# A change to a kernel

A Trainium2 kernel in raw Bass. Each change is traced through the code before it is run; then its result is given, and at the end why.

## The inputs

From the reference program:

~~~python
D_MODEL = 1024
BATCH = 1
SEQ = 256
DEPTH = 2
A_HEAD_DIM = 64
A_HEADS = D_MODEL // A_HEAD_DIM
DILATED_PAIRS = ((128, 1), (512, 4), (2048, 16))
DBLK = 128
MLA_HEADS = D_MODEL // 64
Q_RANK = 3 * D_MODEL // 8
KV_RANK = D_MODEL // 4
NOPE_DIM = 64
ROPE_DIM = 32
QK_DIM = NOPE_DIM + ROPE_DIM
V_DIM = 64
QBLK = 128
ROPE_THETA = 10000.0
N_EXPERTS = 64
N_GROUPS = 8
TOPK_GROUPS = 4
TOP_K = 6
EXPERT_DIM = D_MODEL // 4
SHARED_DIM = D_MODEL // 4
ROUTED_SCALE = 2.5
EXPERT_BLOCK = 256
NORM_EPS = 1e-6
kernel_name = 'yoco_dilated_mla_moe_adaln_block'
_drawn_inputs = setup_inputs
def setup_inputs(seed: int = 0) -> dict:
    key = jax.random.key(seed)
    ks = jax.random.split(key, 40)
    ctr = [0]
    def nxt():
        ctr[0] += 1
        return ks[ctr[0] - 1]
    f32 = jnp.float32
    D = D_MODEL
    n_a, n_b = _layer_split()
    def w(shape, fan_in, scale=1.0):
        return jax.random.normal(nxt(), shape, f32) * (scale * fan_in ** -0.5)
    def gain(shape):
        return 1.0 + 0.05 * jax.random.normal(nxt(), shape, f32)
    def small(shape, s):
        return s * jax.random.normal(nxt(), shape, f32)
    x = jax.random.normal(nxt(), (BATCH, SEQ, D), f32)
    c = jax.random.normal(nxt(), (BATCH, D), f32)
    pos = (jnp.arange(SEQ, dtype=jnp.int32)[None, :]
           + jax.random.randint(nxt(), (BATCH, 1), 0, 64, dtype=jnp.int32))
    return {
        'x': x, 'c': c, 'pos': pos,
        'ada_w': w((DEPTH, D, 6 * D), D, 0.5),
        'ada_b': small((DEPTH, 6 * D), 0.05),
        'norm1_g': gain((DEPTH, D)),
        'norm2_g': gain((DEPTH, D)),
        'a_w_qkv': w((n_a, D, 3 * A_HEADS * A_HEAD_DIM), D),
        'a_q_norm': gain((n_a, A_HEAD_DIM)),
        'a_k_norm': gain((n_a, A_HEAD_DIM)),
        'a_w_o': w((n_a, A_HEADS * A_HEAD_DIM, D), A_HEADS * A_HEAD_DIM),
        'kv_ada_w': w((D, 2 * D), D, 0.5),
        'kv_ada_b': small((2 * D,), 0.05),
        'kv_norm_g': gain((D,)),
        'kv_w_down': w((D, KV_RANK + ROPE_DIM), D),
        'kv_latent_norm': gain((KV_RANK,)),
        'kv_w_uk': w((KV_RANK, MLA_HEADS * NOPE_DIM), KV_RANK),
        'kv_w_uv': w((KV_RANK, MLA_HEADS * V_DIM), KV_RANK),
        'kv_k_norm': gain((QK_DIM,)),
        'b_w_dq': w((n_b, D, Q_RANK), D),
        'b_q_latent_norm': gain((n_b, Q_RANK)),
        'b_w_uq': w((n_b, Q_RANK, MLA_HEADS * QK_DIM), Q_RANK),
        'b_q_norm': gain((n_b, QK_DIM)),
        'b_w_o': w((n_b, MLA_HEADS * V_DIM, D), MLA_HEADS * V_DIM),
        'moe_w_router': w((DEPTH, D, N_EXPERTS), D),
        'moe_router_bias': small((DEPTH, N_EXPERTS), 0.01),
        'moe_w_gate_up': w((DEPTH, N_EXPERTS, D, 2 * EXPERT_DIM), D),
        'moe_w_down': w((DEPTH, N_EXPERTS, EXPERT_DIM, D), EXPERT_DIM),
        'moe_shared_gate_up': w((DEPTH, D, 2 * SHARED_DIM), D),
        'moe_shared_down': w((DEPTH, SHARED_DIM, D), SHARED_DIM),
    }
def setup_inputs(seed=0):
    import zlib
    import numpy as np
    out = dict(_drawn_inputs(seed))
    spreads = {}
    factors = {'kv_norm_g': 4.284,
     'kv_latent_norm': 3.358,
     'kv_k_norm': 5.584,
     'b_q_latent_norm': 4.97,
     'b_q_norm': 7.57}
    for name, (base, spread) in spreads.items():
        noise = np.random.default_rng([zlib.crc32(name.encode()), seed]).standard_normal(out[name].shape)
        drawn = base * np.exp(spread * noise) if base else spread * noise
        out[name] = __import__('jax').numpy.asarray(drawn.astype(out[name].dtype))
    for name, factor in factors.items():
        out[name] = (out[name] * factor).astype(out[name].dtype)
    return out
~~~

## The kernel

This version passes the check below. Parts that the changes do not touch are left out, as marked.

~~~python
from contextlib import ExitStack
import numpy as np
import concourse.bass as bass
from concourse import mybir
P = 128
F32 = mybir.dt.float32
F32R = mybir.dt.float32r
I32 = mybir.dt.int32
ALU = mybir.AluOpType
ACT = mybir.ActivationFunctionType
AX_X = mybir.AxisListType.X
N = 256
NT = N // P
D = 1024
KT = D // P
H = 16
# ... lines 17 to 19 left out
ROPE = 32
QK = HD + ROPE
# ... lines 22 to 25 left out
TOPK = 6
FE = 256
ROUTED_SCALE = 2.5
# ... lines 29 to 38 stand in the diff
XG_SLOT = 3
CH = 2048
# ... lines 41 to 53 stand in the diff
NROWS = _at
NROWS_B = NROWS - P
def constants():
    c = np.zeros((P, NCONST), np.float32)
    q = np.arange(P)[:, None]
    k = np.arange(P)[None, :]
    def put(name, value):
        c[:, CO[name][0]:CO[name][1]] = value
    put("ident", q == k)
    put("tri", q < k)
    put("ones", 1.0)
    dist = np.concatenate([q - k, q + P - k, q - k], axis=1)
    seen = (dist <= 128).astype(np.int64) + (dist % 4 == 0) + (dist % 16 == 0)
    put("logcount", np.where((dist >= 0) & (seen > 0), np.log(np.maximum(seen, 1)), MASKED))
    put("causal", np.where(dist >= 0, 0.0, MASKED))
    put("slot1", np.arange(1, C + 1)[None, :])
# ... lines 70 to 76 stand in the diff
def build(nc: bass.Bass, t: dict, out: bass.AP):
    with ExitStack() as ctx:
        sems = {}
        def sem(name):
            if name not in sems:
                sems[name] = ctx.enter_context(nc.semaphore(name))
            return sems[name]
        def sb(name, shape, dt=F32, scope=ctx):
            return scope.enter_context(nc.sbuf_tensor(name, shape, dt))
        bank = [ctx.enter_context(nc.psum_tensor(f"bank{i}", [P, 512], F32)) for i in range(8)]
        x = sb("x", [P, NT, D])
        xn = sb("xn", [P, NT, D])
        hT = sb("hT", [P, KT, N])
        gate = sb("gate", [P, 2, D])
        ring = sb("ring", [P, RING, CH])
        w_gu_0 = [sb(f"w_gu_0{u}", [P, KT, 2 * FE]) for u in range(2)]
        w_dn_0 = [sb(f"w_dn_0{u}", [P, FE // P, D]) for u in range(2)]
        w_dn_1 = [xn, hT[:, :, :].rearrange("p (f a) n -> p f (a n)", f=FE // P)]
        w_router = sb("w_router", [P, 2, KT, E])
        cst = sb("cst", [P, NCONST])
        vcol = sb("vcol", [P, NROWS])
        bias_row = sb("bias_row", [P, 2, E])
        ropeg = sb("ropeg", [P, 2, ROPE])
# ... lines 100 to 106 stand in the diff
        small = sb("small", [P, 64])
        eps_c = cst[:, CO["eps"][0]:CO["eps"][1]]
        def const(name, rows=P):
            return cst[0:rows, CO[name][0]:CO[name][1]]
        def col(name, i=0, n=1, rows=P):
            return vcol[0:rows, VR[name][0] + i:VR[name][0] + i + n]
        with ExitStack() as early:
            rows_a = sb("rows_a", [P, P], scope=early)
            rows_b = sb("rows_b", [P, P], scope=early)
            diag = sb("diag", [P, KT, P], scope=early)
            pos_k = sb("pos_k", [P, N], I32, scope=early)
            pos_kf = sb("pos_kf", [P, N], scope=early)
        with ExitStack() as att:
            qT = sb("qT", [P, H, N], scope=att)
            kT = sb("kT", [P, H, N], scope=att)
            v_sb = sb("v_sb", [P, NT, D], scope=att)
            negrel = sb("negrel", [P, SC], scope=att)
            smax = sb("smax", [P, H, NT], scope=att)
# ... lines 125 to 130 stand in the diff
                ssq = sb("ssq", [P, 8, 8], scope=first)
                srt = sb("srt", [P, 8, 8], scope=first)
                srs = sb("srs", [P, 8, 8], scope=first)
# ... lines 134 to 137 left out
            with ExitStack() as second:
                q_sb = sb("q_sb", [P, NT, H, QK], scope=second)
                k_sb = sb("k_sb", [P, NT, H, QK], scope=second)
# ... lines 141 to 159 left out
        with ExitStack() as moe:
# ... lines 161 to 190 left out
            onehot = sb("onehot", [E, 5, OVER], scope=moe)
            tab_f = sb("tab_f", [1, OVER + 1], scope=moe)
            tab_i = sb("tab_i", [1, OVER + 2], I32, scope=moe)
            w_gu_1 = [sb(f"w_gu_1{u}", [P, KT, 2 * FE], scope=moe) for u in range(2)]
        w_gu, w_dn = [w_gu_0, w_gu_1], [w_dn_0, w_dn_1]
        xg = [ring[:, XG_SLOT + b, :].rearrange("p (k c) -> p k c", k=KT) for b in range(2)]
        junk = sb("junk", [P, D])
        def interleaved(h, j):
            return h[:, j // 2, :, :].rearrange("t k (c q) -> t c q k", c=KT)[:, 4 * (j % 2):4 * (j % 2) + 4, :, :]
        def in_order(ps):
# ... lines 201 to 207 stand in the diff
                    src = src.rearrange("l (k p) -> (l k) p", p=P)
                else:
                    src = src.rearrange("(k p) -> k p", p=P)
                tile, off = (rows_a, 0) if r0 < P else (rows_b, P)
                loads.append((tile[r0 - off:r1 - off, :], src))
            for name, n, reps in (("a_q_norm", HD, 2), ("a_k_norm", HD, 2), ("b_q_norm", QK, 1), ("kv_k_norm", QK, 1)):
                src = t[name] if len(t[name].shape) == 2 else t[name].rearrange("(a n) -> a n", a=1)
                r = VR[name][0] - P
                for rep in range(reps):
                    loads.append((rows_b[r:r + 1, rep * n:rep * n + n], src))
            return loads
        ROWS_IN = 16 * len(rows_loads())
        chunks = []
        def chunk(name, src, k, n):
# ... lines 222 to 243 stand in the diff
                chunk(("kvd", 1, 0), kvd[:, :, 0:KVR], KT, KVR)
                chunk(("kvd", 1, 1), kvd[:, :, KVR:KVR + ROPE], KT, ROPE)
                dq = by_rows(t["b_w_dq"][0])
                chunk(("dq", 1, 0), dq[:, :, 0:256], KT, 256)
                chunk(("dq", 1, 1), dq[:, :, 256:QR], KT, QR - 256)
                chunk(("uk", 1, 0), by_rows(t["kv_w_uk"]), 2, D)
# ... lines 250 to 255 stand in the diff
            sgu = by_rows(t["moe_shared_gate_up"][l])
            for j in range(2):
                chunk(("sgu", l, j), sgu[:, :, j * 256:(j + 1) * 256], KT, 256)
            chunk(("sdn", l, 0), by_rows(t["moe_shared_down"][l]), 2, D)
        number = {c[0]: i for i, c in enumerate(chunks)}
        def slot(name):
            i = number[name]
            _, _, k, n = chunks[i]
            return ring[:, i % RING, 0:k * n].rearrange("p (k n) -> p k n", k=k)
        def link(eng, ins):
            s = sem("chain_" + eng[0])
            eng[1] += 1
            ins.then_inc(s, 1)
            eng[2].wait_ge(s, eng[1])
        block = ctx.enter_context(nc.Block())
        @block.sync
        def _(sp):
            def load_chunks(names):
                for name in names:
                    i = number[name]
                    _, src, k, n = chunks[i]
                    if i >= RING:
                        sp.wait_ge(sem("chunk_used"), i - RING + 1)
                    sp.dma_start(slot(name), src).then_inc(sem(f"chunk_in{i % RING}"), 16)
            def pair_loads(l, i, which, e0, e1, last_user):
# ... lines 281 to 286 left out
                if which == 1 and last_user is None:
                    sp.wait_ge(sem("chunk_used"), number[("sgu", l, 1)] + 1)
# ... lines 289 to 299 left out
            for l in range(2):
# ... lines 301 to 304 left out
                else:
                    sp.wait_ge(sem("x_new"), 2)
# ... lines 307 to 309 left out
                if l == 0:
                    ahead = order[done:done + RING]
                sp.wait_ge(sem("x_new"), 2 * l + 1)
# ... lines 313 to 317 left out
                trips = sp.value_load(tab_i[0:1, OVER:OVER + 1], min_val=E // 2, max_val=ITEMS // 2)
# ... lines 319 to 322 left out
                with sp.If(trips > E // 2):
                    overflow(E // 2, 0, E // 2 - 2)
                with sp.If(trips > E // 2 + 1):
# ... lines 326 to 334 stand in the diff
            sp.wait_ge(sem("stored"), 16)
        @block.tensor
        def _(pe):
            def use(name):
                i = number[name]
                pe.wait_ge(sem(f"chunk_in{i % RING}"), 16 * (i // RING + 1))
                return slot(name)
            def used(ins):
                ins.then_inc(sem("chunk_used"), 1)
            def mm(o, a, b, first, last):
# ... lines 345 to 351 stand in the diff
                        for ti in range(NT):
# ... lines 353 to 382 stand in the diff
                    for half in range(2):
                        b = bank[half]
                        mm(b[:, :], const("ones"), diag[:, 4 * half:4 * half + 4, :].rearrange("p k n -> p (k n)"), True, True)\
                            .then_inc(sem("gate_ps"), 1)
                    pe.wait_ge(sem("gate_sb"), 2 * (2 * l + g) + 2)
            def attention(l, q_of, k_of):
                heads, pairs = H * l, H // 2 * l
# ... lines 390 to 403 left out
                def values(g):
# ... lines 405 to 407 left out
                    for q, c, ti in ((0, 0, 0), (1, 1, 0), (1, 2, 1)):
                        for u, h in enumerate((2 * g, 2 * g + 1)):
                            last = mm(bank[6][u * HD:(u + 1) * HD, q * P:(q + 1) * P], v_sb[:, ti, h * HD:(h + 1) * HD],
                                      pT_sb[:, h % 4, c * P:(c + 1) * P], c < 2, c != 1)
                    last.then_inc(sem("o_ps"), 1)
# ... lines 413 to 423 stand in the diff
                    if g >= 3:
                        values(g - 3)
                gates(l)
                pe.wait_ge(sem("o_sb"), pairs + H // 2)
                for c in range(4):
                    w = use(("wo", l, c))
                    for ti in range(NT):
                        for k in range(KT):
                            last = mm(bank[4 + c][:, ti * N:(ti + 1) * N], hT[:, k, ti * P:(ti + 1) * P], w[:, k, :],
                                      k == 0, k == KT - 1)
                    used(last)
            def experts(l):
# ... lines 436 to 457 left out
                mm(bank[4][:, E:2 * E], const("tri"), chosen[:, 1, :], False, True).then_inc(sem("ranks"), 1)
# ... lines 459 to 466 left out
                mm(bank[5][0:1, 8:9], flag[:, 3:4], const("ones")[0:E, 0:1], True, True).then_inc(sem("places"), 1)
# ... lines 468 to 497 left out
                def gate_up(p, which, turn, halves, buf, side):
                    pe.wait_ge(sem(f"xg_ready{l}"), halves)
# ... lines 500 to 573 left out
                with pe.If(trips > E // 2):
                    with pe.Fori(E // 2, trips) as p:
                        turn = p - E // 2 + E // 4 + 1
                        gate_up(p, 0, turn, p + 2, 0, 0)
                        scatter(p + 1, False)
                        middle(p)
                        gather_pair(turn + 1)
# ... lines 581 to 596 stand in the diff
                    pe.wait_ge(sem("qkT_sb"), c - 1)
                for b2 in range(2):
                    for ti in range(NT):
                        last = tr(bank[4 + c % 2][:, b2 * N + ti * P:b2 * N + (ti + 1) * P],
                                  qkn[:, c % 3, ti * N + b2 * P:ti * N + (b2 + 1) * P])
                last.then_inc(sem("qkT_ps"), 1)
            for c in range(12):
                w = use(("qkv", 0, c))
                if c >= 4:
                    pe.wait_ge(sem("qkv_sb"), c - 3)
                for ti in range(NT):
                    for k in range(KT):
# ... lines 609 to 615 stand in the diff
            pe.wait_ge(sem("qkT_sb"), 8)
            pair = lambda tt: (lambda h: tt[HD * (h % 2):HD * (h % 2) + HD, h // 2, :])
            attention(0, pair(qT), pair(kT))
            norm_transposes(1)
            experts(0)
            norm_transposes(2)
            for i, (name, b, n) in enumerate(((("kvd", 1, 0), 4, KVR), (("kvd", 1, 1), 5, ROPE), (("dq", 1, 0), 6, 256),
                                              (("dq", 1, 1), 7, QR - 256))):
                w = use(name)
                src = hkvT if name[0] == "kvd" else hT
# ... lines 626 to 679 left out
            norm_transposes(3)
            experts(1)
        @block.scalar
        def _(act):
            A = ["act", 0, act]
            def after(name):
# ... lines 686 to 696 stand in the diff
                act.dma_start(bias_row[:, l, :], t["moe_router_bias"][l:l + 1, :].broadcast_to([P, E])).then_inc(sem("small_in"), 16)
            act.dma_start(ropeg[:, 0, :], t["b_q_norm"][0:1, HD:QK].broadcast_to([P, ROPE])).then_inc(sem("small_in"), 16)
            act.dma_start(ropeg[:, 1, :], t["kv_k_norm"].rearrange("(a n) -> a n", a=1)[:, HD:QK].broadcast_to([P, ROPE]))\
# ... lines 700 to 710 stand in the diff
                        act.wait_ge(sem("x_new"), 2)
# ... lines 712 to 730 stand in the diff
                        for kk in range(2):
                            k = 2 * j + kk
                            last = nc.scalar.activation(dst[:, k, :], bank[j][:, kk * N:(kk + 1) * N], ACT.Identity,
                                                        bias=mod[:, s0 + k:s0 + k + 1], scale=amp[:, a, k:k + 1])
# ... lines 735 to 745 stand in the diff
                                act.wait_ge(sem("pT_ps"), heads + h - 3)
                            for ti, (c0, c1) in enumerate(((0, P), (P, SC))):
                                last = nc.scalar.activation(p_sb[:, h % 4, c0:c1], s_sb[:, h % 4, c0:c1], ACT.Exp,
                                                            bias=nmax[:, h, ti:ti + 1], accum_out=lsum[:, h, ti:ti + 1])
                            last.then_inc(sem("p_ready"), 1)
                    if 2 <= g < H // 2 + 2:
                        if g >= 4:
                            act.wait_ge(sem("o_ps"), pairs + g - 3)
                        for h in (2 * g - 4, 2 * g - 3):
                            act.wait_ge(sem("pT_ps"), heads + h + 1)
                            copy(pT_sb[:, h % 4, :], bank[4 + h % 2][:, 0:SC]).then_inc(sem("pT_sb"), 1)
                    if g >= 3:
                        act.wait_ge(sem("o_ps"), pairs + g - 2)
                        copy(hT[:, g - 3, :], bank[6][:, 0:N]).then_inc(sem("o_sb"), 1)
                gates(l)
            def experts(l):
# ... lines 762 to 764 left out
                for j in range(4):
                    act.wait_ge(sem("h_ps"), 4 * l + j + 1)
                    copy(interleaved(h_hi, j), in_order(bank[j])).then_inc(sem("h_act"), 1)
# ... lines 768 to 780 left out
                def silu(p):
                    act.wait_ge(sem(f"gu_done{l}"), 2 * p + 2)
                    nc.scalar.activation(sg[:, :], bank[5][:, 0:FE], ACT.Silu).then_inc(sem(f"silu_done{l}"), 1)
# ... lines 784 to 792 left out
                trips = act.value_load(tab_i[0:1, OVER:OVER + 1], min_val=E // 2, max_val=ITEMS // 2)
# ... lines 794 to 798 left out
                        y_high(p)
                with act.If(trips > E // 2):
                    with act.Fori(E // 2, trips) as p:
# ... lines 802 to 819 stand in the diff
                        .then_inc(sem("srt"), 1)
                if 2 <= c < 10:
                    b = c - 2
                    act.wait_ge(sem("qkT_ps"), b + 1)
                    src = bank[4 + b % 2][:, :]
                    if b < 4:
                        copy(qT[:, 2 * b:2 * b + 2, :].rearrange("p k n -> p (k n)"), src, scale=qk_gain[:, 0:1])\
                            .then_inc(sem("qkT_sb"), 1)
                    else:
                        copy(kT[:, 2 * b - 8:2 * b - 6, :].rearrange("p k n -> p (k n)"), src).then_inc(sem("qkT_sb"), 1)
# ... lines 830 to 853 left out
            for kk in range(3):
                last = copy(lat_qT[:, kk, :], bank[1 + kk // 2][:, (kk % 2) * N:(kk % 2 + 1) * N],
                            scale=col("b_q_latent_norm", kk))
# ... lines 857 to 866 left out
            def qk_root(n):
                act.wait_ge(sem("qk_ss"), n + 1)
                r = slice(0, 32) if n == 0 else slice(8 * n - 8, 8 * n)
                nc.scalar.activation(hs_row(3 if n == 0 else 2)[:, r], hs_row(1 if n == 0 else 0)[:, r], ACT.Sqrt, bias=eps_c,
                                     scale=1.0 / QK).then_inc(sem("qk_rt"), 1)
            for j in range(4):
# ... lines 873 to 879 left out
                nc.scalar.activation(junk[:, 0:2 * QW].rearrange("p (t h d) -> p t h d", t=NT, d=QK), q_sb[:, :, heads, :],
                                     ACT.Square).then_inc(sem("qk_sq"), 1)
            qk_root(4)
            after(("uv", 1, 0))
            for ti in range(NT):
                copy(v_sb[:, ti, 512:1024], bank[4 + 2 * ti + 1][:, :]).then_inc(sem("up_act"), 1)
            for g in range(8):
                act.wait_ge(sem("mT_ps"), 2 * g + 1)
                copy(qT[0:QK, 2 * g:2 * g + 2, :].rearrange("p k n -> p (k n)"), bank[g % 2][0:QK, :], scale=qk_gain[0:QK, 1:2])\
                    .then_inc(sem("mT_act"), 1)
            attention(1)
            norm(3, ((3, 72, hT),))
            experts(1)
        @block.vector
        def _(dve):
            V = ["dve", 0, dve]
            v = nc.vector
            def after(name):
# ... lines 898 to 922 stand in the diff
                    dve.wait_ge(sem("gate_ps"), 2 * (2 * l + g))
                v.tensor_tensor(diag[:, :, :], const("ident").unsqueeze(1).broadcast_to([P, KT, P]),
                                mod[:, s0:s0 + 8].unsqueeze(2).broadcast_to([P, KT, P]), ALU.mult)\
                    .then_inc(sem("diag"), 1)
            def norm_scale(n):
                dve.wait_ge(sem("x_rt"), n + 1)
                link(V, v.reciprocal(small[:, 4:6], small[:, 2:4]))
                for ti in range(NT):
                    v.tensor_scalar(xn[:, ti, :], x[:, ti, :], small[:, 4 + ti:5 + ti], None, ALU.mult)\
                        .then_inc(sem("xn_ready"), 1)
# ... lines 933 to 938 stand in the diff
                        for kk in range(2):
                            k = 2 * j + kk
                            last = v.tensor_scalar(dst[:, k, :], bank[j][:, kk * N:(kk + 1) * N], amp[:, a, k:k + 1],
                                                   mod[:, s0 + k:s0 + k + 1], ALU.mult, ALU.add)
# ... lines 943 to 949 stand in the diff
                        if g >= 2:
                            dve.wait_ge(sem("p_ready"), heads + 2 * g - 2)
                        if l == 0:
                            for h in both:
                                slope = float(np.exp2(np.float32(-8.0 * (h + 1) / H)))
                                last = v.scalar_tensor_tensor(out=s_sb[:, h % 4, :], in0=negrel[:, :], scalar=slope,
                                                              in1=bank[h % 4][:, 0:SC], op0=ALU.mult, op1=ALU.add)
                            link(V, last)
                        for h in both:
                            src, mask = (s_sb[:, h % 4, :], const("logcount")) if l == 0 else (bank[h % 4], const("causal"))
                            for ti, (c0, c1) in enumerate(((0, P), (P, SC))):
                                last = v.tensor_tensor_reduce(out=s_sb[:, h % 4, c0:c1], in0=src[:, c0:c1],
                                                              in1=mask[:, c0:c1], scale=1.0, scalar=-3e38, op0=ALU.add,
                                                              op1=ALU.max, accum_out=smax[:, h, ti:ti + 1])
                        link(V, last)
                        v.tensor_scalar(nmax[:, 2 * g:2 * g + 2, :], smax[:, 2 * g:2 * g + 2, :], -1.0, None, ALU.mult)\
                            .then_inc(sem("s_ready"), 2)
                    if g >= 1:
                        both = (2 * g - 2, 2 * g - 1)
                        dve.wait_ge(sem("p_ready"), heads + 2 * g)
                        link(V, v.reciprocal(rsum[:, 2 * g - 2:2 * g, :], lsum[:, 2 * g - 2:2 * g, :]))
                        for h in both:
                            for ti, (c0, c1) in enumerate(((0, P), (P, SC))):
# ... lines 973 to 984 stand in the diff
                for c in range(4):
                    after(("wo", l, c))
                    gj = junk[:, (c % 2) * 512:(c % 2) * 512 + 512].rearrange("p (t n) -> p t n", t=NT)
                    link(V, v.tensor_tensor(gj, bank[4 + c][:, :].rearrange("p (t n) -> p t n", t=NT),
                                            gate[:, 0:1, c * N:(c + 1) * N].broadcast_to([P, NT, N]), ALU.mult))
                    xs = x[:, :, c * N:(c + 1) * N]
                    ins = v.tensor_tensor(xs, xs, gj, ALU.add)
                ins.then_inc(sem("x_new"), 1)
                dve.wait_ge(sem("x_new"), 2 * l + 1)
            def experts(l):
# ... lines 995 to 1040 left out
                v.scalar_tensor_tensor(out=slot_of[:, :, 0:E], in0=bank[4][:, 0:NT * E].rearrange("p (t e) -> p t e", t=NT),
                                       scalar=1.0, in1=chosen[:, :, :], op0=ALU.add, op1=ALU.mult).then_inc(sem("slots"), 1)
# ... lines 1043 to 1046 left out
                v.tensor_reduce(flag[:, 3:4], flag[:, 0:3], AX_X, ALU.add).then_inc(sem("flags"), 1)
# ... lines 1048 to 1057 left out
                v.tensor_tensor(flat(sh_h[:, :, :]), flat(sh_g[:, :, :]), bank[7][:, :], ALU.mult).then_inc(sem("sh_h"), 1)
# ... lines 1059 to 1061 left out
                    link(V, v.tensor_scalar(onehot[:, c, :], const("iota", E), place[:, c:c + 1], flag[:, c:c + 1],
                                            ALU.is_equal, ALU.mult))
# ... lines 1064 to 1068 left out
                v.tensor_tensor(onehot[:, 4, :], onehot[:, 4, :], onehot[:, 2, :], ALU.add).then_inc(sem("onehot"), 1)
# ... lines 1070 to 1088 left out
                def expert_pair(p):
# ... lines 1090 to 1098 left out
                    v.tensor_scalar(st[:, :], bank[5][:, 0:N], 0.0, None, ALU.is_gt).then_inc(sem(f"st_ready{l}"), 1)
# ... lines 1100 to 1117 left out
                for ti in range(NT):
                    for half in range(2):
                        c = slice(half * 512, (half + 1) * 512)
                        link(V, v.tensor_tensor(junk[:, c], bank[2 * ti + half][:, :], gate[:, 1, c], ALU.mult))
                        ins = v.tensor_tensor(x[:, ti, c], x[:, ti, c], junk[:, c], ALU.add)
# ... lines 1123 to 1135 stand in the diff
                        .then_inc(sem("ssq"), 1)
                    dve.wait_ge(sem("srt"), c + 1)
                    link(V, v.reciprocal(srs[:, c, :], srt[:, c, :]))
                    if c >= 3:
                        dve.wait_ge(sem("qkT_ps"), c - 2)
                    v.tensor_tensor(qkn[:, c % 3, :].rearrange("p (g d) -> p g d", d=HD),
                                    bank[c % 4][:, :].rearrange("p (g d) -> p g d", d=HD),
                                    srs[:, c, :].unsqueeze(2).broadcast_to([P, 8, HD]), ALU.mult).then_inc(sem("qkv_sb"), 1)
# ... lines 1144 to 1151 left out
                link(V, v.tensor_scalar(ang[:, 0, ti, :], const("inv"), pos_qf[:, ti:ti + 1], None, ALU.mult))
# ... lines 1153 to 1160 left out
            v.tensor_scalar(a3, a3, -1.0, float(np.pi / 2), ALU.mult, ALU.add).then_inc(sem("angles"), 1)
# ... lines 1162 to 1165 left out
            v.tensor_copy(flat(kpe[:, :, :]), bank[5][:, 0:NT * ROPE]).then_inc(sem("lat_raw"), 1)
# ... lines 1167 to 1200 left out
            def q_norm(j):
# ... lines 1202 to 1205 left out
                v.tensor_tensor(qj, qj, hs_row(4)[:, r].rearrange("p (t h) -> p t h", t=NT).unsqueeze(3)
                                .broadcast_to([P, NT, 4, QK]), ALU.mult).then_inc(sem("qk_norm"), 1)
# ... lines 1208 to 1216 left out
            for j in range(4):
# ... lines 1218 to 1225 left out
                v.tensor_reduce(hs_row(0)[:, 8 * j:8 * j + 8], junk[:, 0:2 * QW].rearrange("p (g d) -> p g d", d=QK), AX_X,
                                ALU.add).then_inc(sem("qk_ss"), 1)
# ... lines 1228 to 1243 left out
        def _(pool):
            nc.gpsimd.memset(rows_b[:, :], 0.0).then_inc(sem("rows_zero"), 1)
# ... lines 1246 to 1262 left out
~~~

## The check

Each version is built for the chip and then run in the instruction-level simulator with its race detector on. The run must end, and the outputs must be finite and agree with the reference within bounds. A version can fail by a data race, a semaphore race, a deadlock, NaN or inf, wrong values, a read of memory that it has not written, or a refusal by the build. The simulator fills memory that was never written with NaN and refuses most reads of bytes that still belong to an earlier tile.

## Change 1, to the kernel above

~~~diff
--- before.py
+++ after.py
@@ -29,10 +29,9 @@
 THETA = 10000.0
 EPS = 1e-6
 C = 64
-FIRST_ADA = 8
+ADA = 4 * 512
 OVER = 24
 ITEMS = E + OVER
-ADA_COL = 256
 MASKED = -1e30
 PI = float(np.float32(3.1415925))
 RING = 5
@@ -41,13 +40,13 @@
 SC = 3 * P
 CO, _at = {}, 0
 for _name, _n in (("ident", P), ("tri", P), ("ones", P), ("logcount", SC), ("causal", SC), ("slot1", C),
-                  ("iota", OVER), ("inv", ROPE // 2), ("halves", 2), ("row", 1), ("eps", 1), ("halfpi", 1)):
+                  ("iota", OVER), ("inv", ROPE // 2), ("quarters", 4), ("row", 1), ("eps", 1), ("halfpi", 1)):
     CO[_name] = (_at, _at + _n)
     _at += _n
 NCONST = _at
 VR, _at = {}, 0
 for _name, _n in (("ada_b", 96), ("norm1_g", 16), ("norm2_g", 16), ("kv_ada_b", 16), ("kv_norm_g", 8),
-                  ("c", 8), ("b_q_latent_norm", 3), ("kv_latent_norm", 2), ("a_q_norm", 1),
+                  ("b_q_latent_norm", 3), ("kv_latent_norm", 2), ("a_q_norm", 1),
                   ("a_k_norm", 1), ("b_q_norm", 1), ("kv_k_norm", 1)):
     VR[_name] = (_at, _at + _n)
     _at += _n
@@ -70,7 +69,7 @@
     put("iota", np.arange(OVER)[None, :])
     put("inv", np.power(np.float32(THETA), -np.arange(ROPE // 2, dtype=np.float32) / (ROPE // 2))[None, :])
     put("row", q)
-    put("halves", (q // 64) == np.arange(2)[None, :])
+    put("quarters", q == 32 * np.arange(4)[None, :])
     put("eps", EPS)
     put("halfpi", np.pi / 2)
     return c
@@ -100,7 +99,7 @@
         pos_q = sb("pos_q", [P, NT], I32)
         pos_qf = sb("pos_qf", [P, NT])
         csilu = sb("csilu", [P, KT])
-        ada_row = sb("ada_row", [P, 256])
+        c_col = sb("c_col", [P, KT])
         mod = sb("mod", [P, 2 * 48 + 16])
         amp = sb("amp", [P, 5, KT])
         qk_gain = sb("qk_gain", [P, 2])
@@ -125,6 +124,7 @@
             nmax = sb("nmax", [P, H, NT], scope=att)
             lsum = sb("lsum", [P, H, NT], scope=att)
             rsum = sb("rsum", [P, H, NT], scope=att)
+            ada_row = sb("ada_row", [P, 512], scope=att)
             with ExitStack() as first:
                 qkn = sb("qkn", [P, 3, NT * N], scope=first)
                 sq = sb("sq", [P, 2, NT * N], scope=first)
@@ -201,7 +201,7 @@
             return ps[:, :].rearrange("t (c q k) -> t c q k", c=4, k=KT)
         def rows_loads():
             loads = []
-            for name in ("ada_b", "norm1_g", "norm2_g", "kv_ada_b", "kv_norm_g", "c", "b_q_latent_norm", "kv_latent_norm"):
+            for name in ("ada_b", "norm1_g", "norm2_g", "kv_ada_b", "kv_norm_g", "b_q_latent_norm", "kv_latent_norm"):
                 r0, r1 = VR[name]
                 src = t[name]
                 if len(src.shape) == 2:
@@ -222,22 +222,26 @@
             chunks.append((name, src, k, n))
         def by_rows(w):
             return w.rearrange("(k p) n -> p k n", p=P)
-        def ada_chunk(n):
-            src, j = (t["ada_w"][n // 24], n % 24) if n < 48 else (t["kv_ada_w"], n - 48)
-            chunk(("ada", n), by_rows(src)[:, :, j * 256:(j + 1) * 256], KT, 256)
-        ada_by_qkv = [FIRST_ADA + 2 * c for c in range(12)]
-        at_head = FIRST_ADA + 24
-        ada_by_pair = [[at_head + 3 * g, at_head + 3 * g + 2] if g % 2 == 0 else [at_head + 3 * g + 1] for g in range(H // 2)]
-        for n in range(FIRST_ADA):
-            ada_chunk(n)
+        def ada_chunks(g, k0, k1):
+            for k in range(k0, k1):
+                src, j = (t["ada_w"][g // 3], g % 3) if g < 6 else (t["kv_ada_w"], 0)
+                chunk(("ada", g, k), by_rows(src)[:, k:k + 1, j * ADA:(j + 1) * ADA], 1, ADA)
+        ada_by_qkv = {0: (1, 0, 2), 1: (1, 2, 3), 2: (1, 3, 4), 3: (1, 4, 6), 4: (1, 6, 7), 5: (1, 7, 8),
+                      7: (2, 0, 2), 8: (2, 2, 4), 9: (2, 4, 6), 10: (2, 6, 7), 11: (2, 7, 8)}
+        ada_in_attention = ((3, 6), (4, 5))
+        def ada_by_pair(l, g):
+            return {1: (ada_in_attention[l][0], 0, 3), 2: (ada_in_attention[l][0], 3, 6), 3: (ada_in_attention[l][0], 6, 8),
+                    5: (ada_in_attention[l][1], 0, 3), 6: (ada_in_attention[l][1], 3, 6), 7: (ada_in_attention[l][1], 6, 8)}.get(g)
+        ADA_TURN = {0: 0, 1: 1, 2: 2, 3: 3, 6: 4, 4: 5, 5: 6}
+        AMP_TURN = {0: 1, 1: 2, 2: 4, 3: 5}
+        ada_chunks(0, 0, KT)
         for j in range(12):
             chunk(("qkv", 0, j), by_rows(t["a_w_qkv"][0])[:, :, j * 256:(j + 1) * 256], KT, 256)
-            for n in (0, 1):
-                ada_chunk(ada_by_qkv[j] + n)
+            if j in ada_by_qkv:
+                ada_chunks(*ada_by_qkv[j])
         for g in range(H // 2):
-            for n in ada_by_pair[g]:
-                ada_chunk(n)
-                ada_chunk(n + 1)
+            if ada_by_pair(0, g):
+                ada_chunks(*ada_by_pair(0, g))
         for l in range(2):
             if l == 1:
                 kvd = by_rows(t["kv_w_down"])
@@ -250,6 +254,9 @@
                 for j in range(4):
                     chunk(("uq", 1, j), by_rows(t["b_w_uq"][0])[:, :, j * QW:(j + 1) * QW], 3, QW)
                 chunk(("uv", 1, 0), by_rows(t["kv_w_uv"]), 2, D)
+                for g in range(H // 2):
+                    if ada_by_pair(1, g):
+                        ada_chunks(*ada_by_pair(1, g))
             wo = by_rows(t["a_w_o"][0] if l == 0 else t["b_w_o"][0])
             for j in range(4):
                 chunk(("wo", l, j), wo[:, :, j * 256:(j + 1) * 256], KT, 256)
@@ -326,9 +333,9 @@
                     with sp.Fori(E // 2 + 1, trips) as i:
                         overflow(i, 2 * i - E, i - 1)
                 if l == 0:
-                    load_chunks(ahead[:XG_SLOT])
+                    load_chunks([c for c in ahead if number[c] % RING < XG_SLOT])
                     sp.wait_ge(sem("routed"), 1)
-                    load_chunks(ahead[XG_SLOT:])
+                    load_chunks([c for c in ahead if number[c] % RING >= XG_SLOT])
                     done += RING
             sp.wait_ge(sem("x_new"), 4)
             sp.dma_start(out.rearrange("b (t p) d -> p (b t) d", p=P), x[:, :, :]).then_inc(sem("stored"), 16)
@@ -345,7 +352,7 @@
                 return nc.tensor.matmul(o, a, b, start=first, stop=last)
             def tr(o, a, rows=P):
                 return nc.tensor.transpose(o, a, const("ident")[0:rows, 0:rows])
-            def norm_transposes(n):
+            def norm_transposes(n, wait=True):
                 pe.wait_ge(sem("xn_ready"), 2 * n + 2)
                 for j in range(4):
                     for kk in range(2):
@@ -353,30 +360,23 @@
                             k = 2 * j + kk
                             last = tr(bank[j][:, kk * N + ti * P:kk * N + (ti + 1) * P], xn[:, ti, k * P:(k + 1) * P])
                     last.then_inc(sem("xT_ps"), 1)
-                pe.wait_ge(sem("hT_dve"), 2 * (n + 1))
-                pe.wait_ge(sem("hT_act"), 2 * (n + 1))
-            ada_next = [0]
-            def ada_columns():
-                n = ada_next[0]
-                pe.wait_ge(sem("row_sb"), n // 2)
-                for m in range(2):
-                    c = ADA_COL + 2 * (n - 2) + m
-                    last = mm(bank[7][:, c:c + 3:2], ada_row[:, m * P:(m + 1) * P], const("halves"), True, True)
-                return last
-            def ada_step():
-                if ada_next[0]:
-                    ada_columns()
-                n = ada_next[0]
-                both = [use(("ada", n)), use(("ada", n + 1))]
-                for k in range(0, KT, 2):
-                    for piece in range(2):
-                        for odd in range(2):
-                            r = 64 * piece + 32 * odd
-                            last = mm(bank[7][r:r + 1, 0:256], csilu[:, k + odd:k + odd + 1], both[piece][:, k + odd, :],
-                                      k == 0, k == KT - 2)
-                        if k == KT - 2:
-                            used(last)
-                ada_next[0] += 2
+                if wait:
+                    pe.wait_ge(sem("hT_dve"), 2 * (n + 1))
+                    pe.wait_ge(sem("hT_act"), 2 * (n + 1))
+            def ada_columns(g):
+                pe.wait_ge(sem("row_sb"), ADA_TURN[g] + 1)
+                for m in range(4):
+                    last = mm(bank[7][:, m:m + 13:4], ada_row[:, m * P:(m + 1) * P], const("quarters"), True, True)
+                last.then_inc(sem("ada_ps"), 1)
+            def ada_steps(g, k0, k1):
+                if k0 == 0 and ADA_TURN[g]:
+                    pe.wait_ge(sem("mod_sb"), ADA_TURN[g])
+                for k in range(k0, k1):
+                    w = use(("ada", g, k))
+                    for q in range(4):
+                        last = mm(bank[7][32 * q:32 * q + 1, :], csilu[:, k:k + 1], w[:, 0, q * 512:(q + 1) * 512], k == 0,
+                                  k == KT - 1)
+                    used(last)
             def gates(l):
                 for g in range(2):
                     pe.wait_ge(sem("diag"), 2 * l + g + 1)
@@ -413,11 +413,12 @@
                 for g in range(H // 2 + 3):
                     if g < H // 2:
                         scores(g)
-                        if l == 0:
-                            for _ in ada_by_pair[g]:
-                                ada_step()
-                            if g == H // 2 - 1:
-                                ada_columns().then_inc(sem("ada_ps"), 1)
+                        if l == 0 and g == 0:
+                            ada_columns(2)
+                        if ada_by_pair(l, g):
+                            ada_steps(*ada_by_pair(l, g))
+                    if g in (4, 8):
+                        ada_columns(ada_in_attention[l][g // 4 - 1])
                     if 2 <= g < H // 2 + 2:
                         p_transposes(2 * g - 4)
                         p_transposes(2 * g - 3)
@@ -581,16 +582,20 @@
                         weights_transposed(turn, 0)
                         down(p, 0, turn)
                 scatter(trips + 1, True).then_inc(sem("routed"), 1)
+            pe.wait_ge(sem("csilu"), 1)
+            pe.wait_ge(sem("bank_zero"), 1)
+            ada_steps(0, 0, 2)
             pe.wait_ge(sem("rows_in"), ROWS_IN)
             pe.wait_ge(sem("const_in"), 16)
-            tr(bank[7][:, 0:P], rows_a[:, :])
-            nc.tensor.transpose(bank[7][:, P:NROWS], rows_b[0:NROWS_B, :], const("ident")[0:NROWS_B, 0:NROWS_B])\
+            tr(bank[6][:, 0:P], rows_a[:, :])
+            nc.tensor.transpose(bank[6][:, P:NROWS], rows_b[0:NROWS_B, :], const("ident")[0:NROWS_B, 0:NROWS_B])\
                 .then_inc(sem("vcol_ps"), 1)
-            pe.wait_ge(sem("csilu"), 1)
-            for n in range(FIRST_ADA // 2):
-                ada_step()
-            ada_columns().then_inc(sem("ada_ps"), 1)
-            norm_transposes(0)
+            ada_steps(0, 2, 6)
+            norm_transposes(0, wait=False)
+            ada_steps(0, 6, KT)
+            ada_columns(0)
+            pe.wait_ge(sem("hT_dve"), 2)
+            pe.wait_ge(sem("hT_act"), 2)
             def qk_transposes(c):
                 pe.wait_ge(sem("qkv_sb"), c + 1)
                 if c >= 2:
@@ -609,7 +614,10 @@
                         last = mm(bank[c % 4][:, ti * N:(ti + 1) * N], hT[:, k, ti * P:(ti + 1) * P], w[:, k, :],
                                   k == 0, k == KT - 1)
                 used(last)
-                ada_step()
+                if c == 6:
+                    ada_columns(1)
+                if c in ada_by_qkv:
+                    ada_steps(*ada_by_qkv[c])
                 if 2 <= c < 10:
                     qk_transposes(c - 2)
             pe.wait_ge(sem("qkv_sb"), 12)
@@ -686,11 +694,27 @@
                 act.wait_ge(sem("chunk_used"), number[name] + 1)
             def copy(o, i, **kw):
                 return nc.scalar.activation(o, i, ACT.Copy, **kw)
+            act.dma_start(c_col[:, :], t["c"].rearrange("b (k p) -> p (b k)", p=P), allow_slow_non_contiguous=True)\
+               .then_inc(sem("c_in"), 16)
+            act.dma_start(x[:, :, :], t["x"].rearrange("b (t p) d -> p (b t) d", p=P)).then_inc(sem("x_in"), 16)
             act.dma_start(cst[:, :], t["consts"]).then_inc(sem("const_in"), 16)
             act.wait_ge(sem("rows_zero"), 1)
             for dst, src in rows_loads():
                 act.dma_start(dst, src).then_inc(sem("rows_in"), 16)
-            act.dma_start(x[:, :, :], t["x"].rearrange("b (t p) d -> p (b t) d", p=P)).then_inc(sem("x_in"), 16)
+            act.wait_ge(sem("c_in"), 16)
+            nc.scalar.activation(csilu[:, :], c_col[:, :], ACT.Silu).then_inc(sem("csilu"), 1)
+            def norm_root(n):
+                if n == 0:
+                    act.wait_ge(sem("x_in"), 16)
+                    act.wait_ge(sem("const_in"), 16)
+                else:
+                    act.wait_ge(sem("x_new"), n)
+                squares = junk[:, :] if n else hT[:, 0:D // N, :].rearrange("p k n -> p (k n)")
+                for ti in range(NT):
+                    link(A, nc.scalar.activation(squares, x[:, ti, :], ACT.Square, accum_out=small[:, ti:ti + 1]))
+                nc.scalar.activation(small[:, 2:4], small[:, 0:2], ACT.Sqrt, bias=eps_c, scale=1.0 / D)\
+                    .then_inc(sem("x_rt"), 1)
+            norm_root(0)
             act.dma_start(w_router[:, :, :, :].rearrange("p l k e -> p (l k) e"),
                           t["moe_w_router"].rearrange("l (k p) e -> p (l k) e", p=P)).then_inc(sem("small_in"), 16)
             for l in range(2):
@@ -700,11 +724,9 @@
                .then_inc(sem("small_in"), 16)
             act.dma_start(pos_k[:, :], t["pos"].broadcast_to([P, N])).then_inc(sem("small_in"), 16)
             act.dma_start(pos_q[:, :], t["pos"].rearrange("b (t p) -> p (b t)", p=P), allow_slow_non_contiguous=True).then_inc(sem("small_in"), 16)
-            act.wait_ge(sem("vcol"), 1)
-            nc.scalar.activation(csilu[:, :], col("c", 0, 8), ACT.Silu).then_inc(sem("csilu"), 1)
-            def ada_rows(n):
-                after(("ada", n + 1))
-                copy(ada_row[:, :], bank[7][:, 0:256]).then_inc(sem("row_sb"), 1)
+            def ada_rows(g):
+                after(("ada", g, KT - 1))
+                copy(ada_row[:, :], bank[7][:, :]).then_inc(sem("row_sb"), 1)
             def gates(l):
                 for g in range(2):
                     if l == 1 and g == 0:
@@ -712,19 +734,10 @@
                     for half in range(2):
                         act.wait_ge(sem("gate_ps"), 2 * (2 * l + g) + half + 1)
                         copy(gate[:, g, half * 512:(half + 1) * 512], bank[half][:, :]).then_inc(sem("gate_sb"), 1)
-            def norm_root(n):
-                if n == 0:
-                    act.wait_ge(sem("x_in"), 16)
-                else:
-                    act.wait_ge(sem("x_new"), n)
-                for ti in range(NT):
-                    link(A, nc.scalar.activation(junk[:, :], x[:, ti, :], ACT.Square, accum_out=small[:, ti:ti + 1]))
-                nc.scalar.activation(small[:, 2:4], small[:, 0:2], ACT.Sqrt, bias=eps_c, scale=1.0 / D)\
-                    .then_inc(sem("x_rt"), 1)
             def norm(n, outs):
                 if n:
                     norm_root(n)
-                act.wait_ge(sem("amp"), 1 if n == 0 else 2)
+                act.wait_ge(sem("amp"), AMP_TURN[n])
                 for j in (1, 3):
                     act.wait_ge(sem("xT_ps"), 4 * n + j + 1)
                     for a, s0, dst in outs:
@@ -735,11 +748,12 @@
                     last.then_inc(sem("hT_act"), 1)
             def attention(l):
                 heads, pairs = H * l, H // 2 * l
+                if l == 0:
+                    ada_rows(2)
                 for g in range(H // 2 + 3):
+                    if g in (4, 8):
+                        ada_rows(ada_in_attention[l][g // 4 - 1])
                     if g < H // 2:
-                        if l == 0:
-                            for n in ada_by_pair[g]:
-                                ada_rows(n)
                         for h in (2 * g, 2 * g + 1):
                             act.wait_ge(sem("s_ready"), heads + h + 1)
                             if h >= 4:
@@ -802,18 +816,16 @@
                         silu(p)
                         gathered_pair(p + 3)
                         y_high(p)
-            for n in range(0, FIRST_ADA, 2):
-                ada_rows(n)
-                if n == 2:
-                    norm_root(0)
+            ada_rows(0)
             norm(0, ((0, 0, hT),))
             for c in range(12):
+                if c == 6:
+                    ada_rows(1)
                 if c < 8:
                     after(("qkv", 0, c))
                     if c >= 2:
                         act.wait_ge(sem("ssq"), c - 1)
                     nc.scalar.activation(sq[:, c % 2, :], bank[c % 4][:, :], ACT.Square).then_inc(sem("sq"), 1)
-                ada_rows(ada_by_qkv[c])
                 if c < 8:
                     act.wait_ge(sem("ssq"), c + 1)
                     nc.scalar.activation(srt[:, c, :], ssq[:, c, :], ACT.Sqrt, bias=eps_c, scale=1.0 / HD)\
@@ -898,25 +910,22 @@
                 dve.wait_ge(sem("chunk_used"), number[name] + 1)
             def flat(a):
                 return a.rearrange("p a b -> p (a b)")
+            v.memset(bank[7][:, :], 0.0).then_inc(sem("bank_zero"), 1)
             dve.wait_ge(sem("vcol_ps"), 1)
-            link(V, v.tensor_copy(vcol[:, :], bank[7][:, 0:NROWS]))
-            v.memset(bank[7][:, 0:256], 0.0).then_inc(sem("vcol"), 1)
+            link(V, v.tensor_copy(vcol[:, :], bank[6][:, 0:NROWS]))
             link(V, v.memset(qk_gain[:, 1:2], QK ** -0.5))
             link(V, v.tensor_tensor(qk_gain[:, 0:1], col("a_q_norm"), col("a_k_norm"), ALU.mult))
             link(V, v.tensor_scalar(qk_gain[:, 0:1], qk_gain[:, 0:1], HD ** -0.5, None, ALU.mult))
             link(V, v.scalar_tensor_tensor(out=qk_gain[0:HD, 1:2], in0=col("b_q_norm", rows=HD), scalar=QK ** -0.5,
                                            in1=col("kv_k_norm", rows=HD), op0=ALU.mult, op1=ALU.mult))
-            dve.wait_ge(sem("small_in"), 7 * 16)
-            link(V, v.tensor_copy(pos_kf[:, :], pos_k[:, :]))
-            link(V, v.tensor_copy(pos_qf[:, :], pos_q[:, :]))
-            def modulation(biases, amps):
-                for (b0, bn, bias) in biases:
-                    last = v.tensor_tensor(mod[:, b0:b0 + bn], bank[7][:, ADA_COL + b0:ADA_COL + b0 + bn], bias, ALU.add)
-                link(V, last)
-                for a, s0, g in amps:
-                    last = v.scalar_tensor_tensor(out=amp[:, a, :], in0=mod[:, s0:s0 + 8], scalar=1.0, in1=g, op0=ALU.add,
-                                                  op1=ALU.mult)
-                last.then_inc(sem("amp"), 1)
+            def modulation(g, a=None, s0=None, gain=None):
+                bias = col("kv_ada_b", 0, 16) if g == 6 else col("ada_b", 16 * g, 16)
+                dve.wait_ge(sem("ada_ps"), ADA_TURN[g] + 1)
+                v.tensor_tensor(mod[:, 16 * g:16 * g + 16], bank[7][:, 0:16], bias, ALU.add).then_inc(sem("mod_sb"), 1)
+                dve.wait_ge(sem("mod_sb"), ADA_TURN[g] + 1)
+                if a is not None:
+                    v.scalar_tensor_tensor(out=amp[:, a, :], in0=mod[:, s0:s0 + 8], scalar=1.0, in1=gain, op0=ALU.add,
+                                           op1=ALU.mult).then_inc(sem("amp"), 1)
             def gate_diagonal(l, g):
                 s0 = 48 * l + (16 if g == 0 else 40)
                 if 2 * l + g:
@@ -933,6 +942,7 @@
             def norm(n, outs):
                 if n:
                     norm_scale(n)
+                dve.wait_ge(sem("amp"), AMP_TURN[n])
                 for j in (0, 2):
                     dve.wait_ge(sem("xT_ps"), 4 * n + j + 1)
                     for a, s0, dst in outs:
@@ -943,7 +953,17 @@
                     last.then_inc(sem("hT_dve"), 1)
             def attention(l):
                 heads, pairs = H * l, H // 2 * l
+                if l == 0:
+                    modulation(2, 1, 32, col("norm2_g", 0, 8))
                 for g in range(H // 2 + 1):
+                    if g == 4 and l == 0:
+                        modulation(3, 2, 56, col("norm1_g", 8, 8))
+                    if g == 8 and l == 0:
+                        modulation(6, 4, 104, col("kv_norm_g", 0, 8))
+                    if g == 4 and l == 1:
+                        modulation(4)
+                    if g == 8 and l == 1:
+                        modulation(5, 3, 80, col("norm2_g", 8, 8))
                     if g < H // 2:
                         both = (2 * g, 2 * g + 1)
                         dve.wait_ge(sem("s_ps"), pairs + g + 1)
@@ -973,12 +993,6 @@
                                 last = v.tensor_scalar(p_sb[:, h % 4, c0:c1], p_sb[:, h % 4, c0:c1], rsum[:, h, ti:ti + 1],
                                                        None, ALU.mult)
                             last.then_inc(sem("p_norm"), 1)
-                if l == 0:
-                    dve.wait_ge(sem("ada_ps"), 2)
-                    modulation(((16, 80, col("ada_b", 16, 80)), (96, 16, col("kv_ada_b", 0, 16))),
-                               ((1, 32, col("norm2_g", 0, 8)), (2, 56, col("norm1_g", 8, 8)), (3, 80, col("norm2_g", 8, 8)),
-                                (4, 104, col("kv_norm_g", 0, 8))))
-                    dve.wait_ge(sem("amp"), 2)
                 gate_diagonal(l, 0)
                 gate_diagonal(l, 1)
                 dve.wait_ge(sem("gate_sb"), 4 * l + 4)
@@ -1123,13 +1137,16 @@
                 ins.then_inc(sem("x_new"), 1)
                 dve.wait_ge(sem("x_new"), 2 * l + 2)
             norm_scale(0)
-            dve.wait_ge(sem("ada_ps"), 1)
-            modulation(((0, 16, col("ada_b", 0, 16)),), ((0, 8, col("norm1_g", 0, 8)),))
-            dve.wait_ge(sem("amp"), 1)
+            modulation(0, 0, 8, col("norm1_g", 0, 8))
             norm(0, ((0, 0, hT),))
+            dve.wait_ge(sem("small_in"), 7 * 16)
+            link(V, v.tensor_copy(pos_kf[:, :], pos_k[:, :]))
+            link(V, v.tensor_copy(pos_qf[:, :], pos_q[:, :]))
             v.tensor_scalar(negrel[:, 0:P], pos_kf[:, 0:P], pos_qf[:, 0:1], None, ALU.subtract)
             link(V, v.tensor_scalar(negrel[:, P:SC], pos_kf[:, :], pos_qf[:, 1:2], None, ALU.subtract))
             for c in range(12):
+                if c == 7:
+                    modulation(1)
                 if c < 8:
                     dve.wait_ge(sem("sq"), c + 1)
                     v.tensor_reduce(ssq[:, c, :], sq[:, c % 2, :].rearrange("p (g d) -> p g d", d=HD), AX_X, ALU.add)\
~~~

### Trace

1. Hunks in order.
- Constants: `ADA = 2048`, "quarters" (4 columns) for "halves", row "c" dropped from VR.
- `c_col` is added; `ada_row` becomes [P,512] in `att`.
- Chunks: 7 groups of 8 one-k slabs; new placement maps, `ADA_TURN`, `AMP_TURN`.
- SP: `ahead` is filtered by `number[c] % RING`.
- PE: new `ada_steps`/`ada_columns` on bank 7, row transposes moved to bank 6, split wait in `norm_transposes(0)`.
- ACT: c, x and const loads reordered, Silu from `c_col`, `norm_root(0)` early with `hT` as scratch, new `ada_rows`.
- DVE: bank 7 memset first, per-group `modulation`, position copies later. Semaphores: c_in, bank_zero, mod_sb new; vcol gone.

2. Shapes. A slab is `[:, k:k+1, j*2048:(j+1)*2048]`, 1×2048 elements, exactly `CH`. Each `ada_steps` matmul has lhsT [128,1], rhs [128,512] and output row 32q, 512 fp32, one bank. Start rows 0/32/64/96 are legal. The Trainium skill's PSUM page says `first_mm` clears bank × written quadrants; the four q rows are in four quadrants, so the k==0 start of one does not disturb another. Seven more k accumulate correctly.

3. `ada_columns`: output columns m, m+4, m+8, m+12; for m=3, `3:16:4` is 3, 7, 11, 15. quarters[q,j] is 1 at q=32j, so column m+4j receives ada_row[32j, 128m+p], feature 512j+128m+p = 128(4j+m)+p. The index is right. Each start=True clears bits but not data, and nothing accumulates here.

4. Are unwritten rows of `ada_row` NaN (0×NaN)? `v.memset(bank[7][:, :], 0.0)` with bank_zero precedes the first step. Later groups leave old column values in rows outside 32q, which are finite; in layer 1 the uv result fills the bank. The product with zero is zero.

5. Group meaning: mod[16g:16g+16]. Group 0 has shift1/scale1 of layer 0 (amp s0=8), 1 has gate1/shift2, 2 has scale2 (32) and gate2, 3 has 48..63 (s0=56), 4 has gate 64 and shift 72, 5 has scale 80 and gate 88, 6 has kv 96/104. All uses match. Amp increments come in order 0, 2, 3, 6, 5, giving 1..5; norms want 1, 2, 4, 5: norm 1 after group 2, norm 2 after 6, norm 3 after 5. Correct.

6. Vector rows: NROWS is 169−8=161, NROWS_B 33. Transposes to `bank[6][:, P:NROWS]` use ident 33×33. DVE waits vcol_ps before copying. Bank 6 is next written by values, long after PE has waited on DVE results. No printed line waits on "vcol" any longer.

7. Start of ACT: c_in is waited before Silu; csilu is waited by PE; `norm_root(0)` waits x_in and const_in (eps). Its scratch `hT[:, 0:4, :]` is 1024 wide. The two squares are linked, and DVE writes hT only after `x_rt`, so that overwrite is ordered. Seven small_in loads remain: 1+2+2+1+1. The position copies now follow norm(0). `pos_kf` may share bytes with qT, yet ACT writes qT only after transposes fed by the DVE loop, which follows negrel.

8. Start deadlock? PE does ada 0 slabs 0–1, transposes rows, slabs 2–5, waits xn_ready (needs only x_rt), slabs 6–7, then row_sb≥1. ACT `ada_rows(0)` waits chunk_used 8. DVE waits ada_ps 1, then raises amp. PE waits hT only afterwards. No cycle.

9. qkv loop. Chunk order is qkv j then its ada slabs, as PE uses them. Ada 1 ends at c=5; ACT copies at its c==6; PE columns at c=6; DVE modulation(1) at its c==7. PE at c=7 waits mod_sb≥2. DVE's c=6 body needs qkT_ps≥4, made by PE at c=5. Thus DVE reaches c=7 without PE's c=7. Group 2 ends at c=11.

10. Attention. Before g=0 ACT copies group 2, PE does columns after scores(0), and DVE modulates before its g=0. Group 3 steps at g=1..3. At g=4, ACT has finished g=3, which needs pT_ps 4 and o_ps 1, both from PE g=3. PE columns then run and DVE g=4 is released; PE g=5 waits mod_sb≥4. At g=8, ACT finished g=7 needing pT_ps 12 and o_ps 5 from PE g=7; columns, then DVE g=8 normalises heads 14, 15. No cycle. Layer 1 repeats with turns 5 and 6.

11. WAR on `ada_row`: the next copy waits the next group's last chunk, and its steps come after the previous columns on PE. Bank 7: columns wait row_sb, next steps wait mod_sb. At wo, c=3 writes bank 7 only after gates, which need diag, issued by DVE after its mod_sb wait. All ordered.

12. Bank 7 in layer 1: ACT copies uv from bank 7 (ti=1) before its mT copies. Scores(0) reads qT and reuses banks 0/1 that those copies read, so PE has to have waited on mT_act; that wait itself is left out. It covers the earlier uv reads because the ACT queue is FIFO with the increment on a later copy.

13. Slots. Layer 0 now has 8+12+16+16+4+3 = 59 chunks, formerly 75. `ahead` is 59..63, slots 4,0,1,2,3; the filter loads 60,61,62 early and 59,63 after routed, keeping xg slots 3 and 4 safe. chunk_in semaphores are per slot. Total stays 56 ada slabs, so layer 1 is 69+16, wo at 85, sgu 89/90, sdn 91, the same slots as before.

14. Does xg collide with layer 0's shared weights? Before: sgu1 73→slot 3 and sdn 74→slot 4. Now sgu 56→1, 57→2, sdn 58→3, which is xg[0]. If the first xg[0] write precedes the sdn matmul, a race follows. The deciding lines (468–497) are left out. The old layout already had sdn under xg[1], so an order between sdn and early gathers existed; for xg[0] it is not shown.

15. Space: base loses about 1 KiB, `att` gains 2 KiB; the total cannot be formed. `ada_row` shares bytes with `moe` tensors, but the first w_gu_1 loads wait `sp.wait_ge(sem("x_new"), 2 * l + 1)`, after attention, when the last columns have been read.

16. Weighing: every printed chain closes. The riskiest new access is bank 7 shared by the steps, ACT copy, columns and DVE, closed by `pe.wait_ge(sem("mod_sb"), ADA_TURN[g])` and the row_sb wait. The remaining doubt is sdn in slot 3 (a race if it fails). The forecast is a pass.

Verdict before the run: it passes the check (chance of passing: 70 in 100).

### Result

The version passed the check. It also gave the right result on a Trainium2 chip.

## Why change 1 passed

A near version failed with a data race:

~~~text
RaceCondition: Single-core race (core 0)
WRITE(ring) without proper synchronization with prior op READ(ring) which is PE instruction #2375, but this WRITE is only synchronized with PE instructions through #2374. The current op is SDMA packets on HWDGE queue of SP (qSPDynamicHW) engines 0,1,2,3,4,5,6,7,8,9,10,11,12,13,14,15 (#257 on engine 0).
Prior Instruction I-1989 :  PE Matmult wait:S[gu_in010]>=R[PE_tmp_1913] out=[dt.float32@bank5_set:[[512, 64], [1, 512]]] in=[dt.float32@w_gu_10_set:[[4096, 128], [1, 512]], dt.float32@ring_set+8320:[[10240, 128], [1, 64]]] start_tensor_calc=True stop_tensor_calc=False tile_size=(128, 64) tile_position=(0, 0) 
[cut]
~~~

From that version to this one:

~~~diff
--- before.py
+++ after.py
@@ -334,7 +334,7 @@
                         overflow(i, 2 * i - E, i - 1)
                 if l == 0:
-                    load_chunks(ahead[:XG_SLOT])
+                    load_chunks([c for c in ahead if number[c] % RING < XG_SLOT])
                     sp.wait_ge(sem("routed"), 1)
-                    load_chunks(ahead[XG_SLOT:])
+                    load_chunks([c for c in ahead if number[c] % RING >= XG_SLOT])
                     done += RING
             sp.wait_ge(sem("x_new"), 4)
~~~

The weak point is the refill of the ring after layer 0's experts. Slots 3 and 4 (`XG_SLOT + b`) also hold the gathered `xg` tiles, so loads into them must follow `sp.wait_ge(sem("routed"), 1)`.

In the kernel before the change layer 0 had 75 chunks, and 75 % 5 = 0. The five `ahead` chunks thus took slots 0 to 4 in order, and `ahead[:XG_SLOT]` named slots 0 to 2. Now there are 8 + 12 + 16 + 16 + 4 + 3 = 59 chunks. Taking `ahead` as 59 to 63, which rests on partly omitted lines, the slots are 4, 0, 1, 2, 3. The line `number[c] % RING < XG_SLOT` selects 60, 61, 62; 59 and 63 follow the wait.

The near version kept the positional slice and would issue 59 into slot 4 early. Its message names a PE read at `ring_set+8320`, which is 4 × 2048 + 128, inside `xg[1]`, and an SP-queue write ordered only through PE #2374, not #2375. The message does not name the chunk; `("kvd", 1, 0)`, chunk 59, is likely. The deciding rule is in the code: a slot is `number % RING`, so the split must go by slot. The message confirms it.

The trace in hindsight. The forecast was right. Step 13 decided it: its slots "4,0,1,2,3" and the early set 60, 61, 62 recount correctly, and the near version's race is on slot 4, one of the two slots it kept late. It relied on `ahead` starting at chunk 59, whose lines are partly omitted.

Step 8 is false in "waits xn_ready (needs only x_rt)": the DVE queue first passes `dve.wait_ge(sem("vcol_ps"), 1)`. PE raises that earlier, so no cycle follows.

Step 14 left open whether sdn (58, slot 3) is read before the first `xg[0]` write; it guessed from omitted lines. Step 12 also rested on an omitted wait. The simulator pass found no race in either for this run; the chip run gave the right result but does not itself prove the ordering.

To carry over. When a change alters how many chunks pass through a ring, recompute `number % RING` at each place that splits loads by list position, and check that every slot with a second use is still loaded after its last reader's semaphore.
